# A change to a kernel

A Trainium2 kernel in raw Bass. Each change is traced through the code before it is run; then its result is given, and at the end why.

## The inputs

From the reference program:

~~~python
D_MODEL = 1024
BATCH = 1
SEQ = 1024
DEPTH = 1
DEC_BATCH = 8
DEC_SEQ = 1
PAST_LEN = 256
PAGE_SIZE = 128
N_HEADS = 8
HEAD_DIM = 64
N_KV_HEADS = 2
GROUP = N_HEADS // N_KV_HEADS
BLOCK = 64
N_SELECT = 16
WINDOW = 512
Q_BLOCK = 128
NSA_WIDTH = N_HEADS * HEAD_DIM
KV_WIDTH = 2 * N_KV_HEADS * HEAD_DIM
FORCE_SCORE = 16.0
POOL_WINDOWS = (2, 4, 8, 16)
N_POOL_GROUPS = 4
POOL_WIDTH = 512
POOL_GROUP_DIM = POOL_WIDTH // N_POOL_GROUPS
POOL_HIST = 15
N_BRANCHES = 2
D_FF = 4 * D_MODEL
IN_WIDTH = NSA_WIDTH + 3 * KV_WIDTH + 3 * N_HEADS + POOL_WIDTH + N_BRANCHES * D_MODEL
EPS = 1e-6
kernel_name = "nsa_pool_gated_hybrid_step"
_drawn_inputs = setup_inputs
def setup_inputs(seed: int = 0) -> dict:
    key = jax.random.key(seed)
    ks = jax.random.split(key, 32)
    n_pages = PAST_LEN // PAGE_SIZE
    n_used = DEC_BATCH * n_pages
    n_phys = n_used + (n_used + 3) // 4
    win_buf = min(WINDOW, PAST_LEN)
    def nrm(k, shape, s):
        return jax.random.normal(k, shape, jnp.float32) * s
    page_table = jax.random.permutation(ks[0], n_phys)[:n_used].reshape(DEC_BATCH, n_pages).astype(jnp.int32)
    kv_page_shape = (DEPTH, n_phys, PAGE_SIZE, 2, N_KV_HEADS, HEAD_DIM)
    return {
        "x_prompt": nrm(ks[1], (BATCH, SEQ, D_MODEL), 1.0),
        "x_sample": nrm(ks[2], (DEC_BATCH, DEC_SEQ, D_MODEL), 1.0),
        "cache_cmp_kv": nrm(ks[3], kv_page_shape, 1.0),
        "cache_sel_kv": nrm(ks[4], kv_page_shape, 1.0),
        "state_win_kv": nrm(ks[5], (DEPTH, DEC_BATCH, win_buf, 2, N_KV_HEADS, HEAD_DIM), 1.0),
        "state_pool": nrm(ks[6], (DEPTH, DEC_BATCH, POOL_HIST, POOL_WIDTH), 1.0),
        "page_table": page_table,
        "c_prompt": nrm(ks[7], (BATCH, D_MODEL), 1.0),
        "c_sample": nrm(ks[8], (DEC_BATCH, D_MODEL), 1.0),
        "w_ada": nrm(ks[9], (DEPTH, D_MODEL, 6 * D_MODEL), D_MODEL ** -0.5),
        "b_ada": nrm(ks[10], (DEPTH, 6 * D_MODEL), 0.02),
        "g_pre_mix": 1.0 + nrm(ks[11], (DEPTH, D_MODEL), 0.05),
        "g_post_mix": 1.0 + nrm(ks[12], (DEPTH, D_MODEL), 0.05),
        "g_pre_mlp": 1.0 + nrm(ks[13], (DEPTH, D_MODEL), 0.05),
        "g_post_mlp": 1.0 + nrm(ks[14], (DEPTH, D_MODEL), 0.05),
        "w_in": nrm(ks[15], (DEPTH, D_MODEL, IN_WIDTH), D_MODEL ** -0.5),
        "w_cmp": nrm(ks[16], (DEPTH, 2, BLOCK, HEAD_DIM, HEAD_DIM), (BLOCK * HEAD_DIM) ** -0.5),
        "pos_cmp": nrm(ks[17], (DEPTH, BLOCK, 2, HEAD_DIM), 0.1),
        "w_pool": nrm(ks[18], (DEPTH, N_POOL_GROUPS, POOL_GROUP_DIM, POOL_GROUP_DIM), POOL_GROUP_DIM ** -0.5),
        "pool_scale": 1.0 + nrm(ks[19], (DEPTH, POOL_WIDTH), 0.1),
        "w_up_nsa": nrm(ks[20], (DEPTH, NSA_WIDTH, D_MODEL), NSA_WIDTH ** -0.5),
        "w_up_pool": nrm(ks[21], (DEPTH, POOL_WIDTH, D_MODEL), POOL_WIDTH ** -0.5),
        "w_o": nrm(ks[22], (DEPTH, D_MODEL, D_MODEL), D_MODEL ** -0.5),
        "w_ff1": nrm(ks[23], (DEPTH, D_MODEL, D_FF), D_MODEL ** -0.5),
        "w_ff2": nrm(ks[24], (DEPTH, D_FF, D_MODEL), D_FF ** -0.5),
    }
def setup_inputs(seed=0):
    import zlib
    import numpy as np
    out = dict(_drawn_inputs(seed))
    spreads = {}
    factors = {}
    for name, (base, spread) in spreads.items():
        noise = np.random.default_rng([zlib.crc32(name.encode()), seed]).standard_normal(out[name].shape)
        drawn = base * np.exp(spread * noise) if base else spread * noise
        out[name] = __import__('jax').numpy.asarray(drawn.astype(out[name].dtype))
    for name, factor in factors.items():
        out[name] = (out[name] * factor).astype(out[name].dtype)
    return out
~~~

## The kernel

This version passes the check below. Parts that the changes do not touch are left out, as marked.

~~~python
from contextlib import ExitStack
import concourse.bass as bass
from concourse import mybir
F32 = mybir.dt.float32
F32R = mybir.dt.float32r
BF16 = mybir.dt.bfloat16
I32 = mybir.dt.int32
ACT = mybir.ActivationFunctionType
ALU = mybir.AluOpType
AX = mybir.AxisListType
P = 128
D = 1024
# ... lines 13 to 19 left out
HEADS, KVH, GRP, HD = 8, 2, 4, 64
BLOCK = 64
# ... lines 22 to 27 left out
NCB = TP // BLOCK
NDB = PAST // BLOCK
NCAT = NCB + NS * NDB + 1
# ... lines 31 to 36 left out
SCALE = HD ** -0.5
# ... lines 38 to 46 left out
class Chain:
    def __init__(self, eng, sem):
        self.eng, self.sem, self.n = eng, sem, 0
    def then_wait(self, ins):
        self.n += 1
        ins.then_inc(self.sem, 1)
        self.eng.wait_ge(self.sem, self.n)
# ... lines 54 to 62 left out
    def at(self, name, shape, dt, offset):
        size = 2 if dt == BF16 else 4
        for n in shape[1:]:
            size *= n
        assert self.base + offset + size <= self.end, (name, self.base + offset + size - self.end)
        return self.nc.alloc_sbuf_tensor_at(name, shape, dt, offset=self.base + offset), offset + (size + 31) // 32 * 32
# ... lines 69 to 76 left out
        at = [self.CONSTS + first * self.SLAB + start]
# ... lines 78 to 80 left out
        place.at = at
# ... lines 82 to 97 left out
class Gemm:
    def __init__(self, w, accs, sem, name, parts=1):
# ... lines 100 to 105 left out
    def load(self, sp, src, j, s, first=False):
# ... lines 107 to 110 left out
        else:
            for h in range(2):
                sp.dma_start(self.w.raw[:, s, :, h * HD:(h + 1) * HD], src[h]).then_inc(self.loaded[s], 16)
# ... lines 114 to 185 left out
def hybrid_step(nc, x_prompt, x_sample, cache_cmp_kv, cache_sel_kv, state_win_kv, state_pool, page_table,
                c_prompt, c_sample, w_ada, b_ada, g_pre_mix, g_post_mix, g_pre_mlp, g_post_mlp, w_in,
                w_cmp, pos_cmp, w_pool, pool_scale, w_up_nsa, w_up_pool, w_o, w_ff1, w_ff2,
                y_prompt, y_sample, n_cmp_p, n_sel_p, n_win_p, n_pool_p, n_cmp_s, n_sel_s, n_win_s, n_pool_s):
    with ExitStack() as root:
        sem = Semaphores(nc)
        buf = Buffers(nc)
        def psum(st, name, shape):
            return st.enter_context(nc.psum_tensor(name, shape, F32))
# ... lines 195 to 214 left out
        wq = w_in[0, :, Q_COL:KV_COL].rearrange("(k p) (h c) -> p k h c", p=P, h=KVH)
        q_weights = [[wq[:, :, h, u * HD:(u + 1) * HD] for h in range(KVH)] for u in range(GRP)]
# ... lines 217 to 219 left out
        with ExitStack() as st:
# ... lines 221 to 233 left out
            tp = [psum(st, f"tp{i}", [P, 512]) for i in range(3)]
            adaP = [psum(st, f"adaP{i}", [1 + NS, AC]) for i in range(2)]
# ... lines 236 to 246 left out
            with nc.Block() as block:
# ... lines 248 to 261 left out
                def _(act):
# ... lines 263 to 279 left out
                    for e in range(2 * KD):
                        act.wait_ge(h_ready, e + 1)
                        hf, k = divmod(e, KD)
# ... lines 283 to 287 left out
                def _(pool):
# ... lines 289 to 301 left out
                    pool.affine_select(out=cmask[:], in_=cmask[:], compare_op=ALU.is_ge, fill=MASKED, base=-(BLOCK - 1),
                                       pattern=[[P, NB], [-BLOCK, NCB]], channel_multiplier=1)
# ... lines 304 to 317 left out
                    for e in range(0, 2 * KD, 2):
                        pool.wait_ge(hhi_ready, e + 1)
                        hf, k = divmod(e, KD)
                        c = slice(hf * 512, (hf + 1) * 512)
# ... lines 322 to 327 left out
                def _(pe):
# ... lines 329 to 350 left out
                    for e in range(2 * KD):
                        hf, k = divmod(e, KD)
# ... lines 353 to 362 left out
                def _(dve):
# ... lines 364 to 386 left out
                    def cut_odd(e):
                        hf, k = divmod(e, KD)
                        c = slice(hf * 512, (hf + 1) * 512)
# ... lines 390 to 408 left out
        at = buf.slabs(2)
        qT = at("qT", [P, GRP, T])
        uT = at("uT", [P, 4, T])
        catT = at("catT", [P, 2, NCAT * BLOCK])
# ... lines 413 to 416 left out
        with ExitStack() as st:
            accs = [psum(st, f"in_acc{s}", [P, NCH, 512]) for s in range(2)]
# ... lines 419 to 423 left out
            adaP = [psum(st, f"ada_rest{s}", [P, AC // P, 1 + NS]) for s in range(2)]
# ... lines 425 to 434 left out
            with nc.Block() as block:
# ... lines 436 to 438 left out
                    sp.dma_start(wa[:, c % 2], columns_of(w_ada[0], 2 * D + c * AC, AC)).then_inc(wa_loaded[c % 2], 16)
                @block.sync
                def _(sp):
                    load_ada(sp, 0)
                    load_ada(sp, 1)
                    for u in range(2, NU):
                        j, s = divmod(u, 2)
                        if u < GRP:
                            src = q_weights[u]
                        else:
                            c = KV_COL + (u - 4) * P if u < 10 else G_COL if u == 10 else U_COL + (u - 11) * P
                            src = [columns(w_in[0], c)[:, :, h * HD:(h + 1) * HD] for h in range(2)]
                        g.load(sp, src, j, s)
                        load_ada(sp, u)
                    load_ada(sp, NU)
                @block.scalar
                def _(act):
                    with act.Fori(1, NU // 2) as j:
                        g.cut_hi(act, j, 0)
                        g.cut_hi(act, j, 1)
                    g.cut_hi(act, NU // 2, 0)
                @block.gpsimd
                def _(pool):
                    with pool.Fori(1, NU // 2) as j:
                        g.cut_lo(pool, j, 0)
                        g.cut_lo(pool, j, 1)
                    g.cut_lo(pool, NU // 2, 0)
                @block.tensor
                def _(pe):
                    for s in range(2):
                        g.multiply(pe, 0, s, h_hi, h_lo, first=True)
                        condition(pe, 0, s, first=True)
                    with pe.Fori(1, NU // 2) as j:
                        for s in range(2):
                            g.multiply(pe, j, s, h_hi, h_lo)
                            condition(pe, j, s)
                    g.multiply(pe, NU // 2, 0, h_hi, h_lo)
                    condition(pe, NU // 2, 0)
                    condition(pe, NU // 2, 1)
                @block.vector
                def _(dve):
                    def take_ada(c):
                        at_c, n = 2 * KD + c * AC // P, AC // P
                        dve.wait_ge(ada_done, c + 1)
                        dve.tensor_tensor(ada[:, at_c:at_c + n], adaP[c % 2][:],
                                          vecs[:, at_c:at_c + n].unsqueeze(2).broadcast_to([P, n, 1 + NS]), ALU.add)\
                           .then_inc(ada_taken[c % 2], 1)
                    for u in range(NU):
                        j, s = divmod(u, 2)
                        dve.wait_ge(g.done, u + 1)
                        if u in (4, 5):
                            k = u - 4
                            dve.tensor_copy(catT[:, k, 0:2 * CH].rearrange("p (c t) -> p c t", c=2), accs[s][:, 0:2, 0:CH])
                            dve.tensor_copy(catT[:, k, 2 * CH:TP], accs[s][:, 2, 0:TP - 2 * CH])
                            last = dve.tensor_copy(cnewT[:, k], accs[s][:, 2, TP - 2 * CH:CH])
                        elif u == 10:
                            last = dve.tensor_copy(by_chunk(gT[:]), accs[s][0:24, :, 0:CH])
                        else:
                            dst = qT[:, u] if u < 4 else kvT[:, u - 6] if u < 10 else uT[:, u - 11]
                            last = dve.tensor_copy(by_chunk(dst), g.out(s))
                        last.then_inc(g.freed[s], 1)
                        take_ada(u)
                    take_ada(NU)
                    dve.wait_ge(ada_taken[0], NA // 2)
                    dve.wait_ge(ada_taken[1], NA // 2)
                    dve.tensor_tensor(gt1[:], ada[:, 2 * KD:3 * KD], vec(VG_POST_MIX), ALU.mult)
                    dve.scalar_tensor_tensor(sc2[:], ada[:, 4 * KD:5 * KD], 1.0, vec(VG_PRE_MLP), ALU.add, ALU.mult)
                    dve.tensor_tensor(gt2[:], ada[:, 5 * KD:6 * KD], vec(VG_POST_MLP), ALU.mult)
        at = buf.slabs(5)
        kT_hi = at("kT_hi", [P, 2, T], F32R)
        kT_lo = at("kT_lo", [P, 2, T], F32R)
        v_hi = at("v_hi", [P, 2, NB, P], F32R)
        v_lo = at("v_lo", [P, 2, NB, P], F32R)
        kcT = buf.small("kcT", [P, 2, NCAT])
        kc_hi = buf.small("kc_hi", [P, NCB], F32R)
        kc_lo = buf.small("kc_lo", [P, NCB], F32R)
        vc_hi = buf.small("vc_hi", [NCB, P], F32R)
        vc_lo = buf.small("vc_lo", [NCB, P], F32R)
        vc_dec = buf.small("vc_dec", [NS * NDB, P])
        v_new = buf.small("v_new", [NS, 2, P])
# ... lines 519 to 537 stand in the diff
            kc_done, kc_ready, kchi_ready, kclo_ready, vchi_ready = (sem(n) for n in ("kc_done", "kc_ready", "kchi_ready", "kclo_ready", "vchi_ready"))
            crows_ready, crows_turned, dchain, page_loaded = (sem(n) for n in ("crows_ready", "crows_turned", "dve_chain1", "page_loaded"))
            pt_sb = buf.const("pt_sb", [1, NS * NPG], I32)
            E_POS, E_GATE, E_TOK, E_NEW, E_U, E_UNEW, E_CK, E_VC = 0, 1, 2, 10, 11, 12, 13, 13 + NS
            utok = buf.small("utok", [HIST, PW])
            with nc.Block() as block:
                @block.sync
                def _(sp):
# ... lines 546 to 551 stand in the diff
                            sp.wait_ge(tp_done, E_CK + n - 1)
                        for g in range(NPG):
# ... lines 554 to 563 stand in the diff
                    last.then_inc(klo_ready, 1)
                    for b in range(NB):
                        pool.wait_ge(vhi_ready, b + 1)
                        t = tok[:, b % 2].rearrange("p (a s c) -> p a s c", a=3, s=2)[:, 1:3, 1]
# ... lines 568 to 573 stand in the diff
                    last.then_inc(khi_ready, 1)
                    act.activation(knew[:], kvT[:].rearrange("p (b s) t -> p b s t", b=2)[:, :, 0, TP:T], ACT.Copy)
                    for b in range(NB):
                        act.wait_ge(tp_taken, E_TOK + b + 1)
                        t = tok[:, b % 2]
                        for c, dst in ((0, n_cmp_p), (1, n_sel_p)):
                            act.dma_start(dst[0, 0, b * P:(b + 1) * P].rearrange("t a h d -> t (a h d)"),
                                          t[:, c * 256:(c + 1) * 256]).then_inc(rows_out[b % 2], 16)
                        if b >= NB - WB:
                            w0 = (b - (NB - WB)) * P
                            act.dma_start(n_win_p[0, 0, w0:w0 + P].rearrange("t a h d -> t (a h d)"),
                                          t[:, 512:768]).then_inc(rows_out[b % 2], 16)
                        act.activation(v_hi[:, :, b], t.rearrange("p (a s c) -> p a s c", a=3, s=2)[:, 1:3, 1],
                                       ACT.Copy).then_inc(vhi_ready, 1)
                    act.wait_ge(tp_taken, E_NEW + 1)
                    for c, dst in ((0, n_cmp_s), (1, n_sel_s)):
                        act.dma_start(dst[0, :, 0].rearrange("n a h d -> n (a h d)"), tok[0:NS, 0, c * 256:(c + 1) * 256]).then_inc(small_out, 16)
                    act.dma_start(n_win_s[0, :, PAST - 1].rearrange("n a h d -> n (a h d)"), tok[0:NS, 0, 512:768]).then_inc(small_out, 16)
                    act.dma_start(n_win_s[0, :, 0:PAST - 1].rearrange("n t a h d -> n (t a h d)"),
                                  state_win_kv[0, :, 1:PAST].rearrange("n t a h d -> n (t a h d)")).then_inc(small_out, 16)
                    act.dma_start(n_pool_s[0, :, 0:HIST - 1], state_pool[0, :, 1:HIST]).then_inc(small_out, 16)
                    act.wait_ge(tp_taken, E_U + 1)
# ... lines 596 to 609 stand in the diff
                    act.activation(vc_hi[:], tp[E_VC % 2][0:NCB, 0:P], ACT.Copy).then_inc(vchi_ready, 1)
                    act.wait_ge(rows_out[0], 16 * (2 * 4 + 2))
                    act.wait_ge(rows_out[1], 16 * (2 * 4 + 2))
                @block.tensor
                def _(pe):
                    def slot(e):
                        if e >= 2:
                            pe.wait_ge(tp_taken, e - 1)
                        return tp[e % 2]
                    t = slot(E_POS)
                    pe.wait_ge(pos_loaded, 32)
                    for s in range(2):
                        last = pe.transpose(t[:, s * BLOCK:(s + 1) * BLOCK], posd[:, s].rearrange("j h d -> j (h d)"), ident[0:BLOCK, 0:BLOCK])
                    last.then_inc(tp_done, 1)
                    t = slot(E_GATE)
                    pe.wait_ge(gates_ready, 1)
                    for b in range(NB):
                        pe.transpose(t[:, b * 24:(b + 1) * 24], gT[:, b * P:(b + 1) * P], ident[0:24, 0:24])
                    pe.transpose(t[0:NS, NB * 24:(NB + 1) * 24], gT[:, TP:T], ident[0:24, 0:24]).then_inc(tp_done, 1)
                    sources = [catT[:, 0], catT[:, 1], kvT[:, 0], kvT[:, 1], kvT[:, 2], kvT[:, 3]]
                    for b in range(NB):
                        t = slot(E_TOK + b)
                        for n, x in enumerate(sources):
                            last = pe.transpose(t[:, n * P:(n + 1) * P], x[:, b * P:(b + 1) * P], ident[:])
                        last.then_inc(tp_done, 1)
                    t = slot(E_NEW)
                    for n in range(6):
                        x = cnewT[:, n] if n < 2 else kvT[:, n - 2, TP:T]
                        last = pe.transpose(t[0:NS, n * P:(n + 1) * P], x, ident[:])
                    last.then_inc(tp_done, 1)
                    t = slot(E_U)
                    for n in range(4):
                        last = pe.transpose(t[0:HIST, n * P:(n + 1) * P], uT[:, n, TP - HIST:TP], ident[:])
                    last.then_inc(tp_done, 1)
                    t = slot(E_UNEW)
                    for n in range(4):
                        last = pe.transpose(t[0:NS, n * P:(n + 1) * P], uT[:, n, TP:T], ident[:])
                    last.then_inc(tp_done, 1)
                    for n in range(NS):
                        t = slot(E_CK + n)
                        pe.wait_ge(ck_loaded[n % 2], 16 * NPG * (n // 2 + 1))
                        for s in range(2):
                            for g in range(NPG):
                                last = pe.transpose(t[:, (s * NPG + g) * P:(s * NPG + g + 1) * P], ck[:, n % 2, g, s * P:(s + 1) * P], ident[:])
                        last.then_inc(tp_done, 1)
                    pe.wait_ge(tp_taken, E_VC)
                    for q in range(2 * NWC):
                        s, c = divmod(q, NWC)
                        pe.wait_ge(wc_loaded[q % RWC], 32 * (q // RWC + 1))
# ... lines 659 to 665 stand in the diff
                        last = pe.transpose(tp[(E_VC + 1) % 2][:, s * 64:s * 64 + NCAT], crows[:, s], ident[0:NCAT, 0:NCAT])
                    last.then_inc(crows_turned, 1)
                    t = slot(E_VC)
                    pe.wait_ge(kc_ready, 1)
                    pe.transpose(t[0:NCB, 0:P], kcT[:, 1, 0:NCB], ident[:])
                    pe.transpose(t[0:NS * NDB, P:2 * P], kcT[:, 1, NCB:NCAT - 1], ident[:]).then_inc(tp_done, 1)
                @block.vector
                def _(dve):
                    chain = Chain(dve, dchain)
                    for e in range(E_VC):
                        dve.wait_ge(tp_done, e + 1)
                        t = tp[e % 2]
                        if e == E_POS:
                            last = dve.tensor_copy(catT[:, :, (NCAT - 1) * BLOCK:], t[:, 0:2 * BLOCK].rearrange("p (s j) -> p s j", s=2))
                        elif e == E_GATE:
                            dve.tensor_copy(gtok[:], t[:, 0:NB * 24].rearrange("p (b c) -> p b c", b=NB))
                            last = dve.tensor_copy(gdec8[:], t[0:NS, NB * 24:(NB + 1) * 24])
                        elif e < E_NEW:
                            b = e - E_TOK
                            if b >= 2:
                                dve.wait_ge(vlo_ready, b - 1)
                                dve.wait_ge(rows_out[b % 2], 16 * (2 * (b // 2) + max(0, b // 2 - 2)))
                            last = dve.tensor_copy(tok[:, b % 2], t[:, 0:6 * P])
                        elif e == E_NEW:
                            dve.wait_ge(vlo_ready, NB)
                            dve.wait_ge(rows_out[0], 16 * 10)
                            chain.then_wait(dve.tensor_copy(tok[0:NS, 0], t[0:NS, 0:6 * P]))
                            last = dve.tensor_copy(v_new[:], tok[0:NS, 0].rearrange("p (a s c) -> p a s c", a=3, s=2)[:, 1:3, 1])
                        elif e == E_U:
                            last = dve.tensor_copy(utok[:], t[0:HIST, 0:PW])
                        elif e == E_UNEW:
                            dve.wait_ge(rows_out[1], 16 * 10)
                            last = dve.tensor_copy(tok[0:NS, 1, 0:PW], t[0:NS, 0:PW])
                        else:
                            c = TP + (e - E_CK) * PAST
# ... lines 701 to 707 stand in the diff
                        last = dve.tensor_scalar(kcT[:, s, 0:NCAT - 1], kcT[:, s, 0:NCAT - 1], kcT[:, s, NCAT - 1:NCAT], None, ALU.add)
                    last.then_inc(kc_ready, 1)
                    dve.wait_ge(kchi_ready, 1)
                    dve.tensor_tensor(kc_lo[:], kcT[:, 0, 0:NCB], kc_hi[:].bitcast(F32), ALU.subtract)
                    dve.wait_ge(vchi_ready, 1)
                    dve.tensor_tensor(vc_lo[:], tp[E_VC % 2][0:NCB, 0:P], vc_hi[:].bitcast(F32), ALU.subtract)
                    dve.tensor_copy(vc_dec[:], tp[E_VC % 2][0:NS * NDB, P:2 * P]).then_inc(kclo_ready, 1)
        with ExitStack() as st:
            at = buf.slabs(3)
            wsum = at("wsum", [P, 2, TP])
            hist = at("hist", [NS * HIST, PW])
            ext = at("ext", [P, 4, NS, 16])
            dsum = at("dsum", [P, 4, NS])
            pooled = at("pooled", [P, 4, T])
            wp = at("wp", [P, 4, P])
            ph = psum(st, "ph", [P, 512])
            pp = [psum(st, f"pp{i}", [P, NCH, 512]) for i in range(2)]
            hist_loaded, wp_loaded, hT_done, pooled_ready, mixed_done = (sem(n) for n in ("hist_loaded", "wp_loaded", "hT_done", "pooled_ready", "mixed_done"))
            pchain, gd_loaded, mix_taken = sem("dve_chain2"), sem("gd_loaded"), sem("mix_taken")
            with nc.Block() as block:
                @block.sync
                def _(sp):
                    sp.dma_start(hist[:], state_pool[0].rearrange("n t c -> (n t) c")).then_inc(hist_loaded, 16)
                    sp.dma_start(wp[:], w_pool[0].rearrange("g c d -> c g d")).then_inc(wp_loaded, 16)
                    for n in range(NS):
                        sp.dma_start(gdec[n * HEADS:(n + 1) * HEADS, :], gdec8[n:n + 1, :]).then_inc(gd_loaded, 16)
                    sp.wait_ge(gd_loaded, 16 * NS)
                @block.tensor
                def _(pe):
                    pe.wait_ge(hist_loaded, 16)
                    n = NS * HIST
                    for g in range(4):
                        last = pe.transpose(ph[:, g * n:(g + 1) * n], hist[:, g * P:(g + 1) * P], ident[0:n, 0:n])
                    last.then_inc(hT_done, 1)
                    pe.wait_ge(wp_loaded, 16)
                    for g in range(4):
                        pe.wait_ge(pooled_ready, g + 1)
                        if g >= 2:
                            pe.wait_ge(mix_taken, g - 1)
                        for c in range(NCH):
                            last = pe.matmul(pp[g % 2][:, c, 0:CH], wp[:, g], pooled[:, g, c * CH:(c + 1) * CH], start=True, stop=True)
                        last.then_inc(mixed_done, 1)
                @block.scalar
                def _(act):
                    for g in range(4):
                        act.wait_ge(mixed_done, g + 1)
                        act.activation(by_chunk(uT[:, g]), pp[g % 2][:, :, 0:CH], ACT.Copy, scale=vecs[:, V_POOL + g:V_POOL + g + 1])\
                           .then_inc(mix_taken, 1)
                @block.vector
                def _(dve):
                    chain = Chain(dve, pchain)
                    dve.wait_ge(hT_done, 1)
                    dve.tensor_copy(ext[:, :, :, 0:HIST], ph[:, 0:4 * NS * HIST].rearrange("p (g n t) -> p g n t", g=4, n=NS))
                    chain.then_wait(dve.tensor_copy(ext[:, :, :, HIST], uT[:, :, TP:T]))
                    for g in range(4):
                        win = 2 << g
                        src, n = uT[:, g, 0:TP], 1
                        for r in range(g + 1):
                            dst = wsum[:, r % 2]
                            dve.tensor_copy(dst[:, 0:n], src[:, 0:n])
                            chain.then_wait(dve.tensor_tensor(dst[:, n:TP], src[:, n:TP], src[:, 0:TP - n], ALU.add))
                            src, n = dst, 2 * n
                        chain.then_wait(dve.tensor_tensor(src[:, 0:16], src[:, 0:16], invcnt[:, g], ALU.mult))
                        dve.scalar_tensor_tensor(pooled[:, g, 0:16], uT[:, g, 0:16], -1.0, src[:, 0:16], ALU.mult, ALU.add)
                        dve.scalar_tensor_tensor(pooled[:, g, 16:TP], src[:, 16:TP], 1.0 / win, uT[:, g, 16:TP], ALU.mult, ALU.subtract)
                        chain.then_wait(dve.tensor_reduce(dsum[:, g], ext[:, g, :, 16 - win:16], AX.X, ALU.add))
                        dve.scalar_tensor_tensor(pooled[:, g, TP:T], dsum[:, g], 1.0 / win, uT[:, g, TP:T],
                                                 ALU.mult, ALU.subtract).then_inc(pooled_ready, 1)
        SEL, WIN, CMP = 0, TP, TP + WINDOW + P
        NKP = CMP + NCB
        NG = NB * KVH
        JOBS = 2 * GRP
        PAIRS = JOBS // 2
        LAG = 2
        def dve_heads(i):
            return 1 if i >= 5 else 0
        RING = LAG + 1
        groups = [divmod(n, KVH) for n in range(NG)]
        def key_blocks(i):
            first = max(0, i - WB)
# ... lines 788 to 800 left out
        with ExitStack() as st:
# ... lines 802 to 812 left out
            sps = [psum(st, f"scores{i}", [P, 1024]) for i in range(2)]
            pT = [psum(st, f"pT{i}", [P, 512]) for i in range(RING)]
            out = psum(st, "attn_out", [P, 512])
# ... lines 816 to 819 left out
            def rows_of(kv):
                return slice(kv * HD, (kv + 1) * HD)
            with nc.Block() as block:
                @block.tensor
                def _(pe):
                    def product(dst, rows, g, keys_hi, keys_lo, start, more):
                        for m, (a, b) in enumerate(((q_hi, keys_hi), (q_hi, keys_lo), (q_lo, keys_hi))):
                            last = pe.matmul(dst, a[rows, g], b, start=start and m == 0, stop=(m == 2 and not more),
                                             skip_group_check=True)
                        return last
                    def branch(ps, s, rows, g, k0, k1, masks):
                        for c in range(k0, k1, 512):
                            e = min(c + 512, k1)
                            inside = [(at, m) for at, m in masks if c <= at < e]
                            last = product(ps[:, c - k0:e - k0], rows, g, kT_hi[rows, s, c:e], kT_lo[rows, s, c:e], True, bool(inside))
                            for z, (at_key, m) in enumerate(inside):
                                last = pe.matmul(ps[:, at_key - k0:at_key - k0 + P], identb[:], m[:], start=False,
                                                 stop=(z == len(inside) - 1), skip_group_check=True)
                        return last
                    def scores(n, k):
                        i, kv = groups[n]
                        rows, g, job = rows_of(kv), k % GRP, n * JOBS + k
# ... lines 842 to 846 left out
                        if k >= GRP:
                            last = branch(ps, 0, rows, g, 0, (i + 1) * P, [(i * P, causal)])
                        else:
                            first = max(0, i - WB) * P
                            branch(ps, 1, rows, g, first, (i + 1) * P, [(i * P, causal)] + ([(first, behind)] if i >= WB else []))
                            whole = i < WB
                            c0 = WINDOW + P
                            product(ps[:, c0:c0 + NCB], rows, g, kc_hi[rows, :], kc_lo[rows, :], whole, True)
                            last = pe.matmul(ps[:, c0:c0 + NCB], identb[:], cmask[:, i], start=False, stop=True,
                                             skip_group_check=True)
# ... lines 857 to 871 left out
                    def values(t):
# ... lines 873 to 879 left out
                        for x, (a, p) in enumerate(((a_hi, hi), (a_hi, lo), (a_lo, hi))):
                            last = pe.matmul(out[:], a, p, start=(z == 0 and x == 0),
                                             stop=(t + 1 == blocks_before[n + 1] and x == 2), skip_group_check=True)
# ... lines 883 to 894 left out
                def _(act):
# ... lines 896 to 916 left out
                    def cut_q(i):
                        if i:
                            act.wait_ge(scores_done, JOBS * KVH * i)
                        act.activation(q_hi[:], qT[:, :, i * P:(i + 1) * P], ACT.Copy).then_inc(qhi_ready, 1)
                    def take(n):
                        i, kv = groups[n]
                        rows = rows_of(kv)
                        act.wait_ge(pv_done, blocks_before[n + 1])
                        act.activation(qT[rows, :, i * P:(i + 1) * P], out[rows].rearrange("p (g t) -> p g t", g=GRP),
# ... lines 926 to 929 left out
                    for t in range(NBL):
# ... lines 931 to 936 left out
                        for n, k in jobs[-1:]:
                            exps(n, k)
                            if k == JOBS - 1 and n % KVH == KVH - 1 and n + 1 < NG:
                                cut_q((n + 1) // KVH)
# ... lines 941 to 957 left out
                def _(dve):
# ... lines 959 to 971 left out
                    def shares(n, pair):
# ... lines 973 to 975 left out
                        g = slice(g0, g0 + 2)
                        which = slice(0, 3, 2) if pair < PAIRS // 2 else slice(1, 2)
                        x = share[:, n % 2, g, which]
                        gates = gtok[:, i].rearrange("p (k g b) -> p k g b", k=KVH, g=GRP)[:, kv, g, which]
# ... lines 980 to 1003 left out
                    for t in range(NBL):
# ... lines 1005 to 1010 left out
                        for n, k in jobs_at(t):
                            if k == JOBS - 1 and n % KVH == KVH - 1 and n + 1 < NG:
                                cut_q((n + 1) // KVH)
        sem.recycle()
        gm = Gemm(w, None, sem, "merge")
        up_nsa = w_up_nsa[0].rearrange("(h g d) n -> h d g n", h=KVH, g=GRP)
        up_loaded = sem("up_loaded")
        GATE = (1, 2, 0)
        with ExitStack() as st:
# ... lines 1020 to 1031 left out
            dps = psum(st, "dps", [P, 3, 512])
            tpd = [psum(st, f"tpd{i}", [P, 512]) for i in range(2)]
            ptp = psum(st, "ptp", [P, len(chunks), R])
            dout = psum(st, "dout", [P, R])
# ... lines 1036 to 1039 left out
            with nc.Block() as block:
                @block.sync
                def _(sp):
# ... lines 1043 to 1048 left out
                    for h in range(KVH):
                        sp.dma_start(w.raw[h * HD:(h + 1) * HD, 1, 0:4], up_nsa[h, :, :, 0:P]).then_inc(up_loaded, 16)
# ... lines 1051 to 1056 left out
                def _(pe):
# ... lines 1058 to 1069 left out
                    for br in range(2):
                        ps = dps[0:R, br]
                        pe.matmul(ps[:, PAST:PAST + NS], qa, knew[:, br], start=True, stop=False, skip_group_check=True)
                        pe.matmul(ps[:, PAST:PAST + NS], identb[0:R, 0:R], dmask[:], start=False, stop=True, skip_group_check=True)
                        for n in range(NS):
                            pe.matmul(ps[:, 0:PAST], qz[:, n * R:(n + 1) * R], keysT[:, br, n], start=False, stop=(n == NS - 1),
                                      skip_group_check=True)
                    pe.matmul(dps[0:R, 2, 0:NS * NDB], qa, kcT[:, 0, NCB:NCAT - 1], start=True, stop=False)
# ... lines 1078 to 1084 left out
                    pe.matmul(dout[:], vc_dec[:], pdT[0:NS * NDB, 6], start=True, stop=False, skip_group_check=True)
                    for br, (c, x) in enumerate(((cs, 0), (cw, 3))):
                        pe.matmul(dout[:], v_new[:, br], pdT[0:NS, x + 2], start=False, stop=False, skip_group_check=True)
                        for n in range(NS):
                            own = slice(n * HEADS, (n + 1) * HEADS)
                            for g in range(NPG):
                                last = pe.matmul(dout[:, own], c[:, n, g, P:2 * P], pdT[:, x + g, own], start=False,
                                                 stop=(br == 1 and g == NPG - 1), skip_group_check=True)
# ... lines 1093 to 1106 left out
                def _(dve):
# ... lines 1108 to 1110 left out
                    for kv in range(KVH):
                        rows = slice(kv * HD, (kv + 1) * HD)
                        heads = slice(kv * GRP, (kv + 1) * GRP)
                        chain.then_wait(dve.tensor_copy(qzn[rows, :, heads], qT[rows, :, TP:T].rearrange("p g n -> p n g")))
                    dve.tensor_copy(qall[:], qzn[:, :, 0:HEADS]).then_inc(qz_ready, 1)
                    for e in range(NS):
                        dve.wait_ge(kt_done, e + 1)
                        br, m = divmod(e, NS // 2)
# ... lines 1119 to 1134 left out
                    for kv in range(KVH):
                        rows = slice(kv * HD, (kv + 1) * HD)
                        dve.tensor_copy(qT[rows, :, TP:T].rearrange("p g n -> p n g"),
                                        dout[rows].rearrange("p (n h) -> p n h", n=NS)[:, :, kv * GRP:(kv + 1) * GRP])
        at = buf.slabs(2)
        b_hi = [at("o_hi", [P, 4, T], F32R), at("pool_hi", [P, 4, T], F32R)]
        at = buf.slabs(3)
# ... lines 1142 to 1146 left out
        with ExitStack() as st:
            accs = [psum(st, f"merge_acc{s}", [P, NCH, 512]) for s in range(2)]
# ... lines 1149 to 1153 left out
            with nc.Block() as block:
                @block.sync
                def _(sp):
                    def tile(t, first=False):
                        at_a, at_b, at_up = ((sp.snap(t * P + c) if not first else c) for c in (M_COL, M_COL + D, 0))
                        if not first:
                            g.load(sp, columns(w_in[0], at_a), t * 2, 0)
                            sp.wait_ge(g.lo_ready, t * 4)
                            for h in reversed(range(KVH)):
                                sp.dma_start(w.raw[h * HD:(h + 1) * HD, 1, 0:4], up_nsa[h, :, :, bass.ds(at_up, P)]).then_inc(up_loaded, 16)
# ... lines 1164 to 1237 left out
        at = buf.slabs(4)
        rstd, mean, ntmp = (at(n, [P, T]) for n in ("rstd", "mean", "ntmp"))
        term = at("term", [P, 4, T])
        at = buf.slabs(5, 3 * 8192)
        sqr = at("sqr", [P, 2, T])
        sqsum = at("sqsum", [P, T])
        with ExitStack() as st:
            accs = [psum(st, f"wo_acc{s}", [P, NCH, 512]) for s in range(2)]
            tp = [psum(st, f"x_tp{i}", [P, 512]) for i in range(2)]
# ... lines 1247 to 1252 left out
            with nc.Block() as block:
# ... lines 1254 to 1305 left out
                def _(pe):
# ... lines 1307 to 1312 left out
                    for e in range(2 * KD):
                        hf, k = divmod(e, KD)
# ... lines 1315 to 1331 left out
                def _(dve):
# ... lines 1333 to 1343 left out
                    for e in range(2 * KD):
                        hf, k = divmod(e, KD)
# ... lines 1346 to 1355 left out
        with ExitStack() as st:
            acc = psum(st, "n2_ps", [P, NCH, 512])
# ... lines 1358 to 1407 left out
        with ExitStack() as st:
            accs = [psum(st, f"ff_acc{s}", [P, NCH, 512]) for s in range(2)]
# ... lines 1410 to 1417 left out
            with nc.Block() as block:
                @block.sync
                def _(sp):
                    def up(q, j, s, first=False):
                        g.load(sp, columns(w_ff1[0], (q * KD + 2 * j + s) * P), q * KD + j, s, first=first)
                    def down(q, j, s):
                        rows = w_ff2[0, bass.ds(q * D, D), :]
                        g.load(sp, columns(rows, (2 * j + s) * P), q * KD + HP + j, s)
# ... lines 1426 to 1583 left out
        at = buf.slabs(1)
# ... lines 1585 to 1587 left out
        with ExitStack() as st:
            ytok = buf.slabs(3)("ytok", [P, 4, D])
            acc = psum(st, "n3_ps", [P, NCH, 512])
            tp = [psum(st, f"y_tp{i}", [P, D]) for i in range(2)]
# ... lines 1592 to 1594 left out
            with nc.Block() as block:
# ... lines 1596 to 1617 left out
                def take(eng, copy, b):
                    m = P if b < NB else NS
                    eng.wait_ge(y_turned, b + 1)
                    if b >= 4:
                        eng.wait_ge(y_out[b % 4], 16 * (b // 4))
                    if b:
                        eng.wait_ge(y_taken, b)
# ... lines 1625 to 1654 left out
_INS = ["x_prompt", "x_sample", "cache_cmp_kv", "cache_sel_kv", "state_win_kv", "state_pool", "page_table",
        "c_prompt", "c_sample", "w_ada", "b_ada", "g_pre_mix", "g_post_mix", "g_pre_mlp", "g_post_mlp", "w_in",
        "w_cmp", "pos_cmp", "w_pool", "pool_scale", "w_up_nsa", "w_up_pool", "w_o", "w_ff1", "w_ff2"]
_OUTS = [((1, TP, D), "float32"), ((NS, 1, D), "float32"),
         ((1, 1, TP, 2, KVH, HD), "float32"), ((1, 1, TP, 2, KVH, HD), "float32"),
         ((1, 1, WINDOW, 2, KVH, HD), "float32"), ((1, 1, HIST, PW), "float32"),
         ((1, NS, 1, 2, KVH, HD), "float32"), ((1, NS, 1, 2, KVH, HD), "float32"),
         ((1, NS, PAST, 2, KVH, HD), "float32"), ((1, NS, HIST, PW), "float32")]
# ... lines 1663 to 1679 left out
~~~

## The check

Each version is built for the chip and then run in the instruction-level simulator with its race detector on. The run must end, and the outputs must be finite and agree with the reference within bounds. A version can fail by a data race, a semaphore race, a deadlock, NaN or inf, wrong values, a read of memory that it has not written, or a refusal by the build. The simulator fills memory that was never written with NaN and refuses most reads of bytes that still belong to an earlier tile. The race detector takes semaphore waits and drains, with what follows from them, as order. Queue order serves between TensorE's matmuls and transposes, except in the row-tile case below; on another engine it does not order a compute instruction's write after an earlier compute instruction's read, whatever the distance. It also counts as data races, when nothing orders them, two engines on one PSUM bank and 32-partition quadrant, reads included; two matmuls from different row tiles of one tiling mode into one bank and quadrant; and two Pool instructions in which different Q7 cores both read or both write the same 16 partitions, the cores being counted from each operand's start partition. A wait on an engine's compute instruction covers its earlier compute instructions. Most reads of SBUF or PSUM bytes last written under another tensor's name are refused, padding included.

## Change 1, to the kernel above

~~~diff
--- before.py
+++ after.py
@@ -519,19 +519,25 @@
         knew = buf.const("knew", [P, 2, NS])
         with ExitStack() as st:
             at = buf.slabs(3, scratch3)
-            JC = 4
+            JC = 8
             NWC = BLOCK // JC
             RWC = 4
-            wc = at("wc", [P, RWC, JC, P])
+            wc = at("wc", [P, RWC, JC, HD])
+            def load_wc(eng, h, q):
+                if q >= RWC:
+                    eng.wait_ge(wc_used, q - RWC + 1)
+                s, c = divmod(q, NWC)
+                eng.dma_start(wc[h * HD:(h + 1) * HD, q % RWC], w_cmp[0, s, c * JC:(c + 1) * JC].rearrange("j d e -> d j e"))\
+                   .then_inc(wc_loaded[q % RWC], 16)
             ck = at("ck", [P, 2, NPG, 2 * P])
             tok = at("tok", [P, 2, 6 * P])
             behind_all = buf.tail
             posd = buf.small("posd", [BLOCK, 2, KVH, HD])
             tp = [psum(st, f"sh_tp{i}", [P, 1024]) for i in range(2)]
-            cps = psum(st, "cps", [NCAT, 2, P])
+            cps = psum(st, "cps", [NCAT, 2, 512])
             crows = at("crows", [NCAT, 2, P])
             pos_loaded, ck_loaded = sem("pos_loaded"), [sem(f"ck_loaded{i}") for i in range(2)]
-            wc_zeroed, wc_loaded = sem("wc_zeroed"), [sem(f"wc_loaded{i}") for i in range(RWC)]
+            wc_loaded = [sem(f"wc_loaded{i}") for i in range(RWC)]
             tp_done, tp_taken, wc_used = sem("tp_done"), sem("tp_taken"), sem("wc_used")
             gates_ready, rows_out, small_out = sem("gates_ready"), [sem(f"rows_out{i}") for i in range(2)], sem("small_out")
             vhi_ready, vlo_ready, khi_ready, klo_ready = sem("vhi_ready"), sem("vlo_ready"), sem("khi_ready"), sem("klo_ready")
@@ -546,6 +552,8 @@
                     sp.dma_start(pt_sb[:], page_table.rearrange("n (o g) -> o (n g)", o=1)).then_inc(page_loaded, 16)
                     for h in range(KVH):
                         sp.dma_start(posd[:, :, h], pos_cmp[0]).then_inc(pos_loaded, 16)
+                    for q in range(RWC):
+                        load_wc(sp, 1, q)
                     sp.wait_ge(page_loaded, 16)
                     for n in range(NS):
                         if n >= 2:
@@ -554,10 +562,11 @@
                             page = sp.value_load(pt_sb[0:1, n * NPG + g:n * NPG + g + 1], min_val=0, max_val=NPHYS - 1)
                             sp.dma_start(ck[:, n % 2, g], cache_cmp_kv[0].rearrange("n s a h d -> n s (a h d)")[bass.ds(page, 1)]
                                          .rearrange("n s c -> (n s) c")).then_inc(ck_loaded[n % 2], 16)
+                    for q in range(RWC, 2 * NWC):
+                        load_wc(sp, 1, q)
                     sp.wait_ge(small_out, 16 * 7)
                 @block.gpsimd
                 def _(pool):
-                    pool.memset(wc[:], 0.0).then_inc(wc_zeroed, 1)
                     pool.wait_ge(khi_ready, 1)
                     for s in range(2):
                         last = pool.tensor_tensor(kT_lo[:, s], kvT[:, 2 * s], kT_hi[:, s].bitcast(F32), ALU.subtract)
@@ -568,6 +577,8 @@
                         pool.tensor_tensor(v_lo[:, :, b], t, v_hi[:, :, b].bitcast(F32), ALU.subtract).then_inc(vlo_ready, 1)
                 @block.scalar
                 def _(act):
+                    for q in range(RWC):
+                        load_wc(act, 0, q)
                     act.activation(gT[:], gT[:], ACT.Sigmoid).then_inc(gates_ready, 1)
                     for s in range(2):
                         last = act.activation(kT_hi[:, s], kvT[:, 2 * s], ACT.Copy)
@@ -596,14 +607,8 @@
                     act.dma_start(n_pool_p[0, 0], utok[:]).then_inc(small_out, 16)
                     act.wait_ge(tp_taken, E_UNEW + 1)
                     act.dma_start(n_pool_s[0, :, HIST - 1], tok[0:NS, 1, 0:PW]).then_inc(small_out, 16)
-                    act.wait_ge(wc_zeroed, 1)
-                    for q in range(2 * NWC):
-                        s, c = divmod(q, NWC)
-                        if q >= RWC:
-                            act.wait_ge(wc_used, q - RWC + 1)
-                        for h in range(KVH):
-                            act.dma_start(wc[h * HD:(h + 1) * HD, q % RWC, :, h * HD:(h + 1) * HD],
-                                          w_cmp[0, s, c * JC:(c + 1) * JC].rearrange("j d e -> d j e")).then_inc(wc_loaded[q % RWC], 16)
+                    for q in range(RWC, 2 * NWC):
+                        load_wc(act, 0, q)
                     act.wait_ge(kc_ready, 1)
                     act.activation(kc_hi[:], kcT[:, 0, 0:NCB], ACT.Copy).then_inc(kchi_ready, 1)
                     act.wait_ge(tp_done, E_VC + 1)
@@ -659,7 +664,10 @@
                         rows = catT[:, s].rearrange("p (b j) -> p j b", j=BLOCK)
                         for jj in range(JC):
                             j = c * JC + jj
-                            last = pe.matmul(cps[:, s], rows[:, j], wc[:, q % RWC, jj], start=(j == 0), stop=(j == BLOCK - 1))
+                            for h in range(KVH):
+                                mine = slice(h * HD, (h + 1) * HD)
+                                last = pe.matmul(cps[:, s, mine], rows[mine, j], wc[mine, q % RWC, jj],
+                                                 start=(j == 0 and h == 0), stop=(j == BLOCK - 1 and h == 1), skip_group_check=True)
                         last.then_inc(wc_used, 1)
                     pe.wait_ge(crows_ready, 1)
                     for s in range(2):
@@ -701,7 +709,7 @@
                             last = dve.tensor_copy(catT[:, :, c:c + PAST], t[:, 0:2 * PAST].rearrange("p (s c) -> p s c", s=2))
                         last.then_inc(tp_taken, 1)
                     dve.wait_ge(wc_used, 2 * NWC)
-                    dve.tensor_copy(crows[:], cps[:]).then_inc(crows_ready, 1)
+                    dve.tensor_copy(crows[:], cps[:, :, 0:P]).then_inc(crows_ready, 1)
                     dve.wait_ge(crows_turned, 1)
                     chain.then_wait(dve.tensor_copy(kcT[:], tp[(E_VC + 1) % 2][:, 0:2 * 64].rearrange("p (s c) -> p s c", s=2)[:, :, 0:NCAT]))
                     for s in range(2):
~~~

### Trace

1. Diff in order.
- Hunk 1: `JC` 4 to 8, so `NWC` = 64/8 = 8. `wc` becomes `[P, RWC, JC, HD]`. A helper `load_wc` waits on `wc_used` and increments `wc_loaded`. `cps` becomes `[NCAT, 2, 512]`, and `wc_zeroed` goes.
- Hunk 2: sync issues `load_wc(sp, 1, q)` for q = 0..3 after the `posd` loads.
- Hunk 3: sync issues q = 4..15 after the pages; the Pool memset of `wc` goes.
- Hunk 4: scalar issues `load_wc(act, 0, q)` for q = 0..3 first.
- Hunk 5: the old scalar loop becomes q = 4..15 with `h` = 0.
- Hunk 6: each matmul with K = 128 becomes two, on partitions 0-63 and 64-127, into two column halves of `cps[:, s]`.
- Hunk 7: `crows` is copied from `cps[:, :, 0:P]`.

2. Space. Old `wc`: 4·4·128·4 = 8192 bytes per partition. New: 4·8·64·4 = 8192. `ck`, `tok` and `crows` keep their offsets. In PSUM, `tp` is two tensors of 1024 fp32, four banks; `cps` is now 2·512 fp32, two banks. Six of eight, with `s` = 0 in one bank and `s` = 1 in the next. The space closes.

3. Is any byte of `wc` read without being written, now that the memset is gone? The old tile needed zeros off the diagonal. The new operands are `wc[mine, q % RWC, jj]`, 64 columns wide. For h = 0 the scalar DMA writes partitions 0-63 of slot q % 4, all 8 j and all 64 e; for h = 1 the sync DMA writes partitions 64-127 in full. Source `w_cmp[0, s, c*8:(c+1)*8]` rearranged to d j e is 64 x 8 x 64, the destination's shape. For q = 15, `divmod(15, 8)` gives s = 1, c = 7, rows 56..63, inside BLOCK. Every byte read is written by DMA under the name `wc`.

4. Can `wc_loaded` be met by the wrong increments? Each slot gets 16 from each queue per round, 32 in all. PE waits `32 * (q // RWC + 1)`: q = 0 needs 32, q = 5 needs 64 on slot 1, q = 15 needs 128 on slot 3. A queue may issue q = 4 only after `wc_used >= 1`, which the last matmul of q = 0 raises after PE saw both halves of slot 0. So neither queue can supply a second 16 before the other's first is consumed. For q = 15 the wait is `wc_used >= 12`, so q = 11, the former user of slot 3, is done. The same waits cover the overwriting of `wc`.

5. Does the new placement of the loads deadlock? Sync's first four loads wait for nothing. Its later ones stand after the page loads, whose only printed wait inside is `tp_done` at `E_CK + n - 1`. PE consumes pages, passes `pe.wait_ge(tp_taken, E_VC)` with E_VC = 13 + 8 = 21, and then multiplies. DVE's loop over `range(E_VC)` needs the scalar row stores and Pool's `vlo_ready`, none of which depends on q >= 4. Scalar reaches q >= 4 after the stores that wait on `tp_taken` up to E_UNEW + 1 = 13. Sync's `small_out` wait stands after its loads, and scalar issues all seven of those before its own. Both queues move forward.

6. Does removing `wc_zeroed` lose another ordering? It ordered the memset before the DMAs; with no memset there is no writer left to order. Pool's next instruction has its own `khi_ready` wait.

7. Does the start flag spoil the sum? At j = 0, h = 0 `start` clears the bank's bits over the quadrants written; NCAT is 16 + 32 + 1 = 49 (TP 1024 and PAST 256 by the inputs, BLOCK 64), so two quadrants, partitions 0-63. At j = 0, h = 1 no start is given: columns 64-127 have clear bits, so the matmul overwrites and sets them. From j = 1 both halves accumulate. Under serial execution the result equals the block-diagonal product. `s` = 1 starts in its own bank. Numerically this closes.

8. Are the two halves ordered in PSUM? The inner loop issues, with no wait between:
`for h in range(KVH):` / `last = pe.matmul(cps[:, s, mine], rows[mine, j], wc[mine, q % RWC, jj], ...)`.
First trip, q = 0, jj = 0: h = 0 has K = 64 from partition 0, so its row tile starts at row 0; it writes bank s = 0, partitions 0-48, columns 0-63. h = 1 has K = 64 from partition 64, so its row tile starts at row 64; it writes the same bank, partitions 0-48, columns 64-127. Both are the same shape, hence one tiling mode.
The Trainium skill's PSUM page says that different row tiles may not access one bank at the same time and that software must synchronize them; it measured a collision for two such writes into one bank x quadrant. Disjoint columns do not help, since the unit is bank x quadrant, not address. Its TensorE page says that matmuls in different row groups run concurrently, starting about 4 ns apart.
The only waits in the stream are `wc_loaded` at each q; `wc_used` is raised once per q on the last h = 1 matmul and is not waited on by PE. A middle trip, q = 5, jj = 3 (j = 43), has the same pair, and so has q = 15, jj = 7 (j = 63) in the bank of s = 1. Between jj and jj + 1 the h = 1 and next h = 0 also cross row tiles. TensorE queue order, which the check accepts otherwise, is excluded across row tiles of one tiling mode that write one bank and quadrant. The suspicion stands: adjacent pairs throughout the 64 j of each bank are unordered writes.

9. Did the old code have it? Its single matmul used all 128 partitions, one row tile, so order on the queue sufficed. The split introduces the conflict.

10. Remaining read. DVE waits `wc_used >= 16`, now 2·NWC = 16, then reads `cps[:, :, 0:P]`: 49 x 2 x 128, all columns written, shape of `crows`. A wait on the last matmul covers the earlier ones.

11. Weighing. Loading, slots, semaphores and flags close. The split matmuls of two row tiles into one bank and quadrants 0 and 1, with nothing between, occur on every schedule from the first pair. The forecast is a PSUM data race.

Verdict before the run: it fails with a data race (chance of passing: 5 in 100).

### Result

The version failed with a data race.

~~~text
PsumBankConflict: PSUM bank conflict (core 0): PE WRITE(cps) and the earlier PE WRITE(cps) both use PSUM bank 4, partitions 0-31, and nothing orders them: the earlier instruction is PE instruction #1603 and engine PE is only synchronized with PE instructions through #1602. PSUM collision: two Tensor Engine matmuls from different row tiles (stationary operands at SBUF partitions 0 and 64, tiling mode 64x64) write the same PSUM bank quadrant (partitions 0-48 and 0-48) without ordering. The PE array runs different row tiles of one tiling mode concurrently; on trn2 this is NRT error 1004 (PSUM_COLLISION) at 4 or more fp32 columns per matmul and silently wrong sums at 1-2 columns.
Prior Instruction I-1820 :  PE Matmult wait:S[wc_loaded0]>=32 out=[dt.float32@cps_set:[[1024, 49], [1, 64]]] in=[dt.float32@wc_1302_set:[[2048, 64], [1, 64]], dt.float32@catT_582_set:[[6272, 64], [64, 49]]] start_tensor_calc=True stop_tensor_calc=False tile_size=(64, 64) tile_position=(0, 0) 
Current Instruction I-1821 :  PE Matmult out=[dt.float32@cps_set+64:[[1024, 49], [1, 64]]] in=[dt.float32@wc_1302_set+131072:[[2048, 64], [1, 64]], dt.float32@catT_582_set+401408:[[6272, 64], [64, 49]]] start_tensor_calc=False stop_tensor_calc=False tile_size=(64, 64) tile_position=(64, 0) 
~~~

## Trying a fix

Step 8 found it: #1602 (h = 0, partition 0) and #1603 (h = 1, partition 64) are the first pair, both writing bank 4. One cure is to give each row tile its own bank. Two banks are free, so `cps` gets one per `s` and `h`, keeping the split.

~~~diff
--- before.py
+++ after.py
@@ -535,5 +535,5 @@
             posd = buf.small("posd", [BLOCK, 2, KVH, HD])
             tp = [psum(st, f"sh_tp{i}", [P, 1024]) for i in range(2)]
-            cps = psum(st, "cps", [NCAT, 2, 512])
+            cps = psum(st, "cps", [NCAT, 2, KVH, 512])
             crows = at("crows", [NCAT, 2, P])
             pos_loaded, ck_loaded = sem("pos_loaded"), [sem(f"ck_loaded{i}") for i in range(2)]
@@ -667,6 +667,6 @@
                             for h in range(KVH):
                                 mine = slice(h * HD, (h + 1) * HD)
-                                last = pe.matmul(cps[:, s, mine], rows[mine, j], wc[mine, q % RWC, jj],
-                                                 start=(j == 0 and h == 0), stop=(j == BLOCK - 1 and h == 1), skip_group_check=True)
+                                last = pe.matmul(cps[:, s, h, 0:HD], rows[mine, j], wc[mine, q % RWC, jj],
+                                                 start=(j == 0), stop=(j == BLOCK - 1), skip_group_check=True)
                         last.then_inc(wc_used, 1)
                     pe.wait_ge(crows_ready, 1)
@@ -710,5 +710,5 @@
                         last.then_inc(tp_taken, 1)
                     dve.wait_ge(wc_used, 2 * NWC)
-                    dve.tensor_copy(crows[:], cps[:, :, 0:P]).then_inc(crows_ready, 1)
+                    dve.tensor_copy(crows[:].rearrange("p s (h c) -> p s h c", h=KVH), cps[:, :, :, 0:HD]).then_inc(crows_ready, 1)
                     dve.wait_ge(crows_turned, 1)
                     chain.then_wait(dve.tensor_copy(kcT[:], tp[(E_VC + 1) % 2][:, 0:2 * 64].rearrange("p (s c) -> p s c", s=2)[:, :, 0:NCAT]))
~~~

Each bank now sees one row tile, whose writes queue order covers, and each has its own start at j = 0. `tp` takes four banks and `cps` four, exactly eight; a left-out allocation living through this stage would overflow, but the attention stage also uses eight. The copy moves 49 x 2 x 2 x 64 elements and restores the old column order. The remaining risk is a fault in the new loads that the first message hid. Chance of passing: 88 in 100.

The patched version passed the check.

The run confirms that the patched version passes the check; it was not run on a chip. The patch cures the fault: each row tile has its own banks, the two halves remain separate, and no wait is added. It gives up two PSUM banks, so this stage fills all eight. The instruction numbers in the cause are assigned wrongly: "#1602 (h = 0, partition 0) and #1603 (h = 1, partition 64)". The message gives #1603 to the earlier matmul, h = 0; #1602 is the last instruction that counts as ordered, and the h = 1 matmul has no such number.

## Why change 1 failed

The deciding rule is on the Trainium skill's PSUM page: software must order two TensorE writes from different row tiles of one tiling mode into one bank and quadrant. Before the change, one matmul over all 128 partitions formed a single row tile, so queue order was enough. A run on a chip would fail too: the skill page measured error 1004 at 4 or more fp32 columns, and here there are 64.

The trace in hindsight. The forecast was right, and step 8 decided it. Recounted and holding: NCAT 16 + 32 + 1 = 49; four plus two banks in the failing version, so `cps` begins at bank 4 as reported; 8192 bytes for either `wc`; the q = 15 waits 12 and 128; seven `small_out` increments. The patched version keeps the same loads and waits and still has no memset, so the doubts of steps 3 to 6 close in the simulator.

To carry over. When a matmul is split by partition range into parts that run as separate row tiles of one tiling mode, check that no two of them write the same PSUM bank and quadrant without a semaphore wait or an explicit drain that orders them; queue order and disjoint columns do not separate them.
